# A change to a kernel

A Trainium2 kernel in Tile. Each change is traced through the code before it is run; then its result is given, and at the end why.

## The inputs

From the reference program:

~~~python
D_MODEL = 1024
BATCH = 1
SEQ = 256
DEPTH = 2
GRID_W = 64
CTX_LEN = 256
EPS = 1e-6
NEG_INF = -1e30
N_MOD = 6
D_FF = 4 * D_MODEL
ROPE_BASE = 10000.0
HY_WIDTH = D_MODEL // 2
HY_SHORT = 3
HY_EMB = 33
HY_BANDS = (HY_EMB - 1) // 2
HY_HIDDEN = 64
HY_TARGET = 1e-2
HY_FAST_PCT = 0.3
HY_SLOW_PCT = 1.5
HY_MIN_DECAY = -math.log(HY_TARGET) / HY_SLOW_PCT
HY_MAX_DECAY = -math.log(HY_TARGET) / HY_FAST_PCT
ATT_HEADS = 8
ATT_KV_HEADS = 2
ATT_GROUP = ATT_HEADS // ATT_KV_HEADS
HEAD_DIM = 64
ATT_WIDTH = ATT_HEADS * HEAD_DIM
KV_WIDTH = ATT_KV_HEADS * HEAD_DIM
WINDOW = 128
BLOCK = 128
EV_IN = 3 * HY_WIDTH + ATT_WIDTH + 2 * KV_WIDTH
EV_OUT = HY_WIDTH + ATT_WIDTH
RET_HEADS = 4
RET_DK = D_MODEL // RET_HEADS
RET_DV = 2 * RET_DK
RET_CHUNK = 128
RET_QK = RET_HEADS * RET_DK
RET_V = RET_HEADS * RET_DV
OD_IN = 2 * RET_QK + 3 * RET_V
OD_OUT = RET_V
N_EVEN = (DEPTH + 1) // 2
N_ODD = DEPTH // 2
kernel_name = 'hybrid_hyena_swa_retention_dit'
~~~

The reference program's inputs, by name, type and shape:

~~~text
x: float32 [1, 256, 1024]
c: float32 [1, 1024]
ctx: float32 [1, 256, 1024]
c_ctx: float32 [1024]
ada_w: float32 [2, 1024, 6144]
ada_b: float32 [2, 6144]
norm_mix_g: float32 [2, 1024]
norm_mlp_g: float32 [2, 1024]
mlp_w1: float32 [2, 1024, 4096]
mlp_w2: float32 [2, 4096, 1024]
ev_w_in: float32 [1, 1024, 2304]
ev_w_out: float32 [1, 1024, 1024]
hy_conv_w: float32 [1, 3, 1536]
hy_conv_b: float32 [1, 1536]
hy_w1: float32 [1, 33, 64]
hy_b1: float32 [1, 64]
hy_w2: float32 [1, 64, 64]
hy_b2: float32 [1, 64]
hy_w3: float32 [1, 64, 1024]
hy_freq: float32 [1, 64]
hy_decay: float32 [1, 2, 512]
hy_bias: float32 [1, 512]
attn_sink: float32 [1, 8]
od_w_in: float32 [1, 1024, 8192]
od_w_out: float32 [1, 2048, 1024]
ret_log_rate: float32 [1, 2, 4]
final_g: float32 [1024]
~~~

## The kernel

This version passes the check below. Parts that the changes do not touch are left out, as marked.

~~~python
import math
from contextlib import nullcontext
import numpy as np
import concourse.bass as bass
import concourse.tile as tile
from concourse import mybir
F32 = mybir.dt.float32
F32R = mybir.dt.float32r
BF16 = mybir.dt.bfloat16
AF = mybir.ActivationFunctionType
ALU = mybir.AluOpType
AX = mybir.AxisListType
P = 128
D = 1024
KT = 8
SEQ = 256
TOK = 512
D_FF = 4096
EPS = 1e-6
GRID_W = 64
HY = 512
NFREQ = 256
NEG = -1e30
TWO_PI = 2.0 * math.pi
MAGIC = 1.5 * 2.0**23
RET_HEADS = 4
MLP1_TAGS = ((("qh", "ql"), ("kh0", "kl0")), (("kh1", "kl1"), ("vh", "vl")))
PRIO = 400
NORM_PRIO = 700
START_PRIO = 2000
T2_MLP, T2_EVEN, T2_ODD = 8, 8, 6
EVEN_MORE = 1
SINE2 = 1
W_AT = 3
SLOT0 = (2, 2, 2)
SLOTS = ((1, 1, 1, 1, 1, 1), (1, 1, 1, 1, 1, 1), (1, 1, 1, 1, 1, 1), (1, 0, 1, 0, 0, 0))
SPREAD2 = 2
SH_A, SC_A, G_A, SH_M, SC_M, G_M = range(6)
PAR = {}
_n = 0
for _name, _w in (
    ("cc", 16), ("mix_g0", 8), ("mix_g1", 8), ("mlp_g0", 8), ("mlp_g1", 8), ("fin_g", 8),
    ("ada_b0", 48), ("ada_b1", 48), ("conv_w", 36), ("conv_b", 12),
    ("sink", 8), ("rate", 8), ("hy", 3),
):
    PAR[_name] = (_n, _n + _w)
    _n += _w
N_PAR = _n
CST = {}
_n = 0
for _name, _w in (("ident", 128), ("tneg", 2), ("wf", 2)):
    CST[_name] = (_n, _n + _w)
    _n += _w
N_CST = _n
def unit_list():
    u = []
    def a(name, kts, c0):
        u.append((name, tuple(kts), tuple(range(c0, c0 + 128))))
    def b(name, cols, js=range(4)):
        for j in js:
            u.append((name, (2 * j, 2 * j + 1), tuple(cols)))
    def mlp(layer):
        def w1(g):
            if g == 0:
                b(f"w1_{layer}", range(512))
            for m in range(4 if g == 0 else 0, 8):
                a(f"w1_{layer}", range(8), g * 1024 + m * 128)
        def w2(g):
            for m in range(8):
                a(f"w2_{layer}", range(8 * g, 8 * g + 8), m * 128)
        w1(0)
        for g in range(1, 4):
            w1(g)
            w2(g - 1)
        w2(3)
    iq, ik, iv = 1536, 2048, 2176
    def qcols(t):
        return [*range(iq + 64 * t, iq + 64 * t + 64), *range(iq + 64 * (4 + t), iq + 64 * (4 + t) + 64)]
    b("ev_in", [*range(ik, ik + 128), *range(iv, iv + 128), *qcols(0), *qcols(1)])
    for t in (2, 3):
        u.append(("ev_in", tuple(range(8)), tuple(qcols(t))))
    for i in range(4):
        a("ev_in", range(8), 512 + 128 * i)
        a("ev_in", range(8), 1024 + 128 * i)
    for i in range(4):
        a("ev_in", range(8), 128 * i)
    b("ev_out", range(512), (2, 3, 0, 1))
    for m in range(4, 8):
        a("ev_out", range(8), 128 * m)
    mlp(0)
    for hd in range(RET_HEADS):
        b("od_in", [*range(256 * hd, 256 * hd + 256), *range(1024 + 256 * hd, 1024 + 256 * hd + 256)])
        if 0 < hd < 3:
            od_out_units(u, hd - 1)
        for base in (2048, 4096, 6144):
            b("od_in", range(base + 512 * hd, base + 512 * hd + 512))
    od_out_units(u, 2)
    od_out_units(u, 3)
    mlp(1)
    return u
def od_out_units(u, hd):
    for mp in range(4):
        u.append(("od_out", tuple(range(4 * hd, 4 * hd + 4)), tuple(range(256 * mp, 256 * mp + 256))))
class Build:
    def __init__(self, tc, I, out, dbg=None):
        self.tc, self.nc, self.I, self.out, self.dbg = tc, tc.nc, I, out, dbg
        nc = self.nc
        self.V, self.S, self.G, self.PE = nc.vector, nc.scalar, nc.gpsimd, nc.tensor
        self.queue = []
        self.engines = {mybir.EngineType.PE, mybir.EngineType.Activation, mybir.EngineType.DVE}
        self.n_units = len(unit_list())
        self.unit_made = 0
    def dump(self, name, ap):
        if self.dbg is not None and name in self.dbg:
            self.nc.sync.dma_start(self.dbg[name], ap)
    def mm(self, o, lhsT, rhs, start, stop):
        return self.PE.matmul(o, lhsT=lhsT, rhs=rhs, start=start, stop=stop)
    def mm3(self, o, lhs, rhs, first, last):
        (lh, ll), (rh, rl) = lhs, rhs
        self.mm(o, lh, rh, first, False)
        self.mm(o, lh, rl, False, False)
        self.last_mm = self.mm(o, ll, rh, False, last).ins
    def tt(self, o, a, b, op, eng=None):
        return (eng or self.V).tensor_tensor(o, a, b, op=op)
    def lo(self, o, x, hi, eng=None):
        return self.tt(o, x, hi.bitcast(F32), ALU.subtract, eng)
    def psm(self):
        return self.ps.tile([P, 512], F32, tag="m", name="psm", bufs=3)
    def psa(self):
        return self.ps.tile([P, 512], F32, tag="a", name="psa", bufs=3)
    def four(self):
        return [self.psm(), self.psm(), self.psm(), self.psa()]
    def psd(self):
        return self.ps.tile([P, 512], F32, tag="d", name="psd", bufs=1)
    def psn(self):
        return self.ps.tile([P, 512], F32, tag="n", name="psn", bufs=1)
    def t2(self, n=512):
        return self.tmp2.tile([P, n], F32, tag="t2", name="t2", bufs=self.n_t2)
    def nq(self):
        return self.tmp.tile([P, 512], F32, tag="nq", name="nq", bufs=4)
    def raw(self, src):
        t = self.wp.tile([P, 1024], F32, tag="raw", name="raw", bufs=5)
        self.last_dma = self.nc.sync.dma_start(t, src).ins
        return t
    def unit_raw(self):
        src = self.raw(self.I["w"][self.unit_made])
        self.unit_made += 1
        return src
    def make_unit(self, src=None):
        with self.tc.high_priority(PRIO):
            src = src or self.unit_raw()
            hi = self.wp.tile([P, 1024], F32R, tag="wh", name="wh", bufs=3)
            lo = self.wp.tile([P, 1024], F32R, tag="wl", name="wl", bufs=3)
            self.S.copy(hi, src)
            self.lo(lo, src, hi)
        return hi, lo
    def make_ahead(self):
        if self.unit_made < self.n_units:
            self.queue.append(self.make_unit())
    def unit(self, ahead=2):
        while len(self.queue) < ahead and self.unit_made < self.n_units:
            self.queue.append(self.make_unit())
        return self.queue.pop(0)
    def ada_mm(self, ps, kt, j, n, rhs):
        self.PE.matmul(
            ps[32 * j : 32 * j + 32, 0:n], lhsT=self.csil[:, kt, :], rhs=rhs,
            start=kt == 0, stop=kt == 7, tile_position=(0, 32 * j),
        )
    def ada_out(self, layer, ps, n, runs):
        sb = self.tmp.tile([P, n], F32, tag="ad", name="ad", bufs=1)
# ... lines 171 to 177 left out
        for vec, kt, nk, f in runs:
            nj = nk // nb
            m = self.mod[layer][:, vec, kt : kt + nk]
            p0 = PAR[f"ada_b{layer}"][0] + 8 * vec + kt
            bias = self.par[:, p0 : p0 + nk].rearrange("p (j b) -> p j b", b=nb).unsqueeze(3).to_broadcast([P, nj, nb, 2])
            self.tt(m.rearrange("p (j b) i -> p j b i", b=nb), src[:, f // nb : f // nb + nj, :, 0:2], bias, ALU.add)
            if vec in (SC_A, SC_M):
                g0 = PAR[("mix_g" if vec == SC_A else "mlp_g") + str(layer)][0] + kt
                g = self.par[:, g0 : g0 + nk].unsqueeze(2).to_broadcast([P, nk, 2])
                self.V.scalar_tensor_tensor(m, m, 1.0, g, op0=ALU.add, op1=ALU.mult)
    def ada_first(self, fg):
        raws = []
        for c in range(4):
            raws.append(self.raw(self.I["ada0"][fg, c]))
            if c == W_AT:
                self.first_raw = self.unit_raw()
        self.last_load = self.last_dma
        ps = self.psd() if fg % 2 == 0 else self.psa()
        for c in range(4):
            for h in range(2):
                for j in range(4):
                    self.ada_mm(ps, 2 * c + h, j, P, raws[c][:, 512 * h + P * j : 512 * h + P * j + P])
            if c < 3:
                yield 1
        for _ in self.ada_out(0, ps, P, [(SH_A, 2 * fg, 2, 0), (SC_A, 2 * fg, 2, 2)]):
            yield 1
        yield 1
    def ada(self, layer, *vecs):
        ps = self.psd()
        n = 256 * len(vecs)
        for kt in range(KT):
            raws = [self.raw(self.I["ada"][layer, v, kt]) for v in vecs]
            for j in range(4):
                c = j * n
                self.ada_mm(ps, kt, j, n, raws[c // 1024][:, c % 1024 : c % 1024 + n])
            if kt == KT - 1:
                for x in self.ada_out(layer, ps, n, [(v, 0, 8, 8 * i) for i, v in enumerate(vecs)]):
                    yield x
            yield
    def ada_v(self, layer, vec, n):
        acc = [self.tmp2.tile([P, 1024], F32, tag="ac", name="ac", bufs=2) for _ in range(n)]
        for kt in range(KT):
            src = self.raw(self.I["ada"][layer, vec, kt])
            for i, a in enumerate(acc):
                c = self.csil[:, kt, i : i + 1]
                if kt:
# ... lines 224 to 228 left out
        for j in range(4):
            for i, a in enumerate(acc):
                self.PE.matmul(
                    ps[32 * j : 32 * j + 32, 0:256], lhsT=self.sel[:, i], rhs=a[:, 256 * j : 256 * j + 256],
# ... lines 233 to 237 left out
    def more(self, n=1):
        for _ in range(n):
            while self.adas:
                try:
                    if next(self.adas[0]):
                        return
                    break
                except StopIteration:
                    self.adas.pop(0)
    def all_adas(self):
        while self.adas:
            self.more()
    def square(self, kt, g):
        sq = self.nq()
        self.S.activation(sq[:, g], self.res[:, kt, g], AF.Square)
        return sq
    def sums(self, T, n):
        acc = self.nq()
        g = slice(0, T)
        first = self.square(0, g)
        for kt in range(1, n):
            sq = self.square(kt, g)
            self.tt(acc[:, g], (first if kt == 1 else acc)[:, g], sq[:, g], ALU.add)
        return acc
    def rstd(self, acc, n, g, psr):
        rs = self.rstd_first(acc, n, g)
        self.across(rs, (g.stop - g.start) // P, psr[:, g], self.nq())
        return psr[:, g]
    def rstd_first(self, acc, n, g):
        return self.inv_sqrt(self.rstd_sums(self.rstd_parts(acc, n, g), g), (g.stop - g.start) // P, D)
    def rstd_parts(self, acc, n, g):
        for kt in range(n, KT - 1):
            sq = self.square(kt, g)
            self.tt(acc[:, g], acc[:, g], sq[:, g], ALU.add)
        return [acc] + ([self.square(KT - 1, g)] if n < KT else [])
    def rstd_sums(self, parts, g, ps=None):
        nt = (g.stop - g.start) // P
        ps = self.psa() if ps is None else ps
        for i, x in enumerate(parts):
            for t in range(nt):
                ts = slice(g.start + t * P, g.start + t * P + P)
                self.mm(ps[:, 2 * t : 2 * t + 2], x[:, ts], self.ones[:, 0:2], i == 0 and t == 0, i == len(parts) - 1 and t == nt - 1)
        return ps[:, 0 : 2 * nt].rearrange("p (t x) -> p t x", x=2)[:, :, 0]
    def across(self, rs, n, ps, dg):
        self.mm(ps, self.ones, self.diagonal(rs, n, dg), True, True)
    def diagonal(self, rs, n, dg):
        dg = dg[:, : n * P]
        self.tt(
            dg.rearrange("p (t j) -> p t j", t=n),
            self.ident.unsqueeze(1).to_broadcast([P, n, P]),
            rs.unsqueeze(2).to_broadcast([P, n, P]), ALU.mult,
        )
        return dg
    def inv_sqrt(self, x, n, count, eps=EPS):
        V = self.V
        v, r, a = (self.small.tile([P, 4], F32, tag=f"nw{i}", name="nw")[:, :n] for i in range(3))
        self.S.activation(r, x, AF.Sqrt, bias=self.eps if eps else 0.0, scale=1.0 / count)
        V.tensor_scalar(v, x, 1.0 / count, eps, op0=ALU.mult, op1=ALU.add)
        V.reciprocal(r, r)
        V.scalar_tensor_tensor(a, r, -0.5, r, op0=ALU.mult, op1=ALU.mult)
        self.tt(a, a, v, ALU.mult)
        V.scalar_tensor_tensor(r, a, 1.5, r, op0=ALU.add, op1=ALU.mult)
        return r
    def modulated(self, layer, sh, sc, psr, h, kts, g):
        mod = self.mod[layer]
        parts = []
        for kt in kts:
            t = self.nq()
            for i in range(2):
                s = slice(max(g.start, SEQ * i), min(g.stop, SEQ * i + SEQ))
                if s.start < s.stop:
                    parts.append((kt, t, s, mod[:, sc, kt, i : i + 1], mod[:, sh, kt, i : i + 1]))
        for kt, t, s, a, b in parts:
            r = psr[:, s.start - g.start : s.stop - g.start]
            self.V.scalar_tensor_tensor(t[:, s], self.res[:, kt, s], a, r, op0=ALU.mult, op1=ALU.mult)
            self.last_act = self.S.activation(h[kt][0][:, s], t[:, s], AF.Identity, bias=b).ins
        for kt, t, s, a, b in parts:
            self.last_lo = self.V.scalar_tensor_tensor(h[kt][1][:, s], t[:, s], b, h[kt][0][:, s].bitcast(F32), op0=ALU.add, op1=ALU.subtract).ins
    def norm_late(self, layer, sh, sc, h, part):
        lat = slice(0, SEQ)
        mod = self.mod[layer]
        dg = self.nq()
        self.V.memset(dg[:, SEQ : SEQ + 2], 1.0 / P)
        for i, (hi, lo) in enumerate(self.h_whole):
            x, y = (z.rearrange("p (k t) -> p k t", k=4)[:, :, SEQ:] for z in (hi, lo))
            shift = mod[:, sh, 4 * i : 4 * i + 4, :]
            self.S.copy(x, shift)
            self.lo(y, shift, x)
        with self.tc.high_priority(NORM_PRIO):
            for kt in range(KT):
                r, c = self.res[:, kt, lat], mod[:, sc, kt, 0:1]
                self.S.activation(h[kt][0][:, lat], r, AF.Copy, scale=c)
                self.V.scalar_tensor_tensor(h[kt][1][:, lat], r, c, h[kt][0][:, lat].bitcast(F32), op0=ALU.mult, op1=ALU.subtract)
        acc = self.sums(SEQ, 6)
        with self.tc.manual_schedule(engines={mybir.EngineType.PE}):
            for j in range(3):
                part(j, None, (0, 1))
            sums = self.rstd_sums(self.rstd_parts(acc, 6, lat), lat, self.psd())
            part(3, None, (0, 1))
            with self.tc.high_priority(NORM_PRIO):
                self.diagonal(self.inv_sqrt(sums, 2, D), 2, dg)
            ps = self.psn()
            self.mm(ps[:, : SEQ + 2], self.ones, dg[:, : SEQ + 2], True, True)
            self.rms = self.tmp2.tile([P, SEQ + 2], F32, tag="diff", name="rms", bufs=1)
            with self.tc.high_priority(NORM_PRIO):
                self.S.copy(self.rms, ps[:, : SEQ + 2])
    def norm_proj(self, layer, sh, sc, h, part):
        lat, ctx = slice(0, SEQ), slice(SEQ, TOK)
        acc, both, late = self.begun
        prio = lambda: self.tc.high_priority(NORM_PRIO)
        def mod(g, *kts):
            with prio():
                self.modulated(layer, sh, sc, both if g is lat else other, h, kts, g)
        with self.tc.manual_schedule(engines=self.engines):
            mod(lat, 0, 1)
            late()
            part(0, lat, (0,))
            with prio():
                sums = self.rstd_sums(self.rstd_parts(acc, 6, ctx), ctx)
            part(0, lat, (1,))
            mod(lat, 2, 3)
            with prio():
                dg = self.diagonal(self.inv_sqrt(sums, 2, D), 2, self.nq())
            self.make_ahead()
            part(1, lat, (0,))
            mod(lat, 4, 5)
            with prio():
                other = self.psa()[:, ctx]
                self.mm(other, self.ones, dg, True, True)
            part(1, lat, (1,))
            mod(ctx, 0, 1)
            part(2, lat, (0, 1))
            mod(ctx, 2, 3)
            part(0, ctx, (0, 1))
            mod(ctx, 4, 5)
            self.make_ahead()
            part(1, ctx, (0, 1))
            mod(lat, 6, 7)
            part(2, ctx, (0, 1))
            mod(ctx, 6, 7)
            self.make_ahead()
            part(3, lat, (0, 1))
            part(3, ctx, (0, 1))
    def split(self, pool, tag, src, n):
        hi = pool.tile([P, n], F32R, tag=tag, name="hi")
        lo = pool.tile([P, n], F32R, tag=tag, name="lo")
        self.S.copy(hi, src)
        self.lo(lo, src, hi)
        return hi, lo
    def add_res(self, ps, layer, vec, m, g):
        for i in range(2):
            s = slice(max(g.start, SEQ * i), min(g.stop, SEQ * i + SEQ))
            if s.start < s.stop:
                r = self.res[:, m, s]
                self.V.scalar_tensor_tensor(r, ps[:, s], self.mod[layer][:, vec, m, i : i + 1], r, op0=ALU.mult, op1=ALU.add)
    def split_part(self, h, pss):
        us = {}
        def part(j, g, xs):
            if j not in us:
                us[j] = self.unit(1)
            wh, wl = us[j]
            for x in xs:
                kt = 2 * j + x
                for m in range(4):
                    c = x * 512 + m * 128
                    g = g or slice(0, SEQ + 2)
                    self.mm3(
                        pss[m][:, g], (wh[:, c : c + 128], wl[:, c : c + 128]), (h[kt][0][:, g], h[kt][1][:, g]),
                        kt == 0 and g.start == 0, kt == 7 and (g.stop == TOK or self.T == SEQ),
                    )
        return part
    def proj_k(self, h, pss, kts, first, last, u=None, x0=0, ms=range(4)):
        wh, wl = u or self.unit()
        for x, kt in enumerate(kts):
            for m in ms:
                c = (x + x0) * 512 + m * 128
                self.mm3(pss[m], (wh[:, c : c + 128], wl[:, c : c + 128]), h[kt], first and x == 0, last and x == len(kts) - 1)
    def proj_a(self, h, T, ps=None, u=None, g=None, kts=range(8)):
        ps = self.psm() if ps is None else ps
        wh, wl = u or self.unit()
        g = g or slice(0, T)
        for kt in kts:
            c = kt * 128
            self.mm3(ps[:, g], (wh[:, c : c + 128], wl[:, c : c + 128]), (h[kt][0][:, g], h[kt][1][:, g]), kt == 0, kt == 7)
        return ps
    def tail(self, h, T, layer, vec, ms):
        lat, ctx = slice(0, SEQ), slice(SEQ, TOK)
        acc = self.sums(TOK, 6)
        us = [self.unit(1) for _ in ms]
        pss = [self.psm() for _ in ms]
        both = self.psn()[:, lat]
        prio = lambda: self.tc.high_priority(NORM_PRIO)
        with self.tc.manual_schedule(engines=self.engines):
            self.proj_a(h, T, pss[0], us[0], lat)
            with prio():
                self.add_res(pss[0], layer, vec, ms[0], lat)
            self.make_ahead()
            self.proj_a(h, T, pss[1], us[1], lat)
            with prio():
                self.add_res(pss[1], layer, vec, ms[1], lat)
            self.proj_a(h, T, pss[0], us[0], ctx, kts=range(4))
            with prio():
                rs = self.rstd_first(acc, 6, lat)
                dg = self.diagonal(rs, 2, self.nq())
            self.proj_a(h, T, pss[0], us[0], ctx, kts=range(4, 8))
            self.add_res(pss[0], layer, vec, ms[0], ctx)
            self.proj_a(h, T, pss[1], us[1], ctx, kts=range(5))
            with prio():
                self.mm(both, self.ones, dg, True, True)
            self.make_ahead()
            self.proj_a(h, T, pss[1], us[1], ctx, kts=range(5, 8))
        self.begun = acc, both, lambda: self.add_res(pss[1], layer, vec, ms[1], ctx)
    def mlp(self, layer, T, spread=0, pool=None):
        tc = self.tc
        with nullcontext(pool) if pool else tc.tile_pool(name="mlp", bufs=1, reuse_waits="tile") as pool:
            if layer == 0:
                self.tmp2, self.n_t2 = pool, T2_MLP
            TW = T if layer == 0 else T + 2
            h = self.h_tiles(pool, TW)
            self.T = T
            first = self.four()
            part = self.split_part(h, first)
            if layer == 0:
                self.norm_proj(layer, SH_M, SC_M, h, part)
            else:
                self.norm_late(layer, SH_M, SC_M, h, part)
            hid = {}
            end = self.last_mm
            def evac(g, m, ps):
                if m == 0:
                    tags = [("hh", "hl")] * 2 if layer == 0 else MLP1_TAGS[g % 2]
                    hid[g] = [[pool.tile([P, 4 * T], F32R, tag=x, name="hid", bufs=1 if layer else 4) for x in pair] for pair in tags]
                hh, hl = hid[g][m // 4]
                sl = slice((m % 4) * T, (m % 4) * T + T)
                q = self.t2()
                if layer == 0:
                    r = self.t2()
                    self.S.activation(r[:, :T], ps[:, :T], AF.Relu)
                    self.tt(q[:, :T], r[:, :T], r[:, :T], ALU.mult)
                else:
                    self.tt(q[:, :TW], ps[:, :TW], self.rms, ALU.mult)
                def rest():
                    if layer:
                        self.S.activation(q[:, :T], q[:, :T], AF.Relu, bias=q[:, T : T + 1])
                        self.S.activation(q[:, :T], q[:, :T], AF.Square)
                    self.S.copy(hh[:, sl], q[:, :T])
                    self.lo(hl[:, sl], q[:, :T], hh[:, sl])
                return rest
            def w1(g):
                m0 = 0
                if g == 0:
                    m0 = 4
                    for rest in [evac(g, m, ps) for m, ps in enumerate(first)]:
                        rest()
                for m in range(m0, 8):
                    evac(g, m, self.proj_a(h, TW, self.psa() if layer and g == 0 and m < 6 else None))()
                    with self.tc.issue_after(end), self.tc.issue_after(self.last_lo):
                        self.more(spread)
            def w2(g):
                hs = []
                for kt in range(8):
                    hh, hl = hid[g][kt // 4]
                    sl = slice((kt % 4) * T, (kt % 4) * T + T)
                    hs.append((hh[:, sl], hl[:, sl]))
                if layer and g == 3:
                    self.final(hs)
# ... lines 504 to 515 left out
    def h_tiles(self, pool, T):
        h = []
        self.h_whole = []
        for i in range(2):
            hh = pool.tile([P, 4 * T], F32R, tag=f"hx{i}", name="hx")
            hl = pool.tile([P, 4 * T], F32R, tag=f"hy{i}", name="hy")
            self.h_whole.append((hh, hl))
            h += [(hh[:, j * T : j * T + T], hl[:, j * T : j * T + T]) for j in range(4)]
        return h
    def sine(self, o, ps, n, par):
        V = self.V
        fr, b = par
        a = self.t2()[: 64, :n]
        k = self.t2()[: 64, :n]
        V.tensor_scalar(a, ps, b, fr, op0=ALU.add, op1=ALU.mult)
        yield
        V.tensor_scalar(k, a, 1.0 / TWO_PI, MAGIC, op0=ALU.mult, op1=ALU.add)
        yield
        V.tensor_scalar(k, k, MAGIC, None, op0=ALU.subtract)
        yield
        c1 = 6.28125
# ... lines 537 to 544 left out
    def filter_loads(self, pool):
        nc, I = self.nc, self.I
        self.hp = pool.tile([64, 384], F32, tag="c2", name="hyp")
        nc.sync.dma_start(self.hp, I["hyp"])
        row = pool.tile([1, 1536], F32, tag="pt", name="row")
        nc.sync.dma_start(row, I["hyrow"])
        for i in range(4):
            nc.sync.dma_start(self.res[:, 2 * i : 2 * i + 2], I["x"][:, 2 * i : 2 * i + 2])
        w3 = pool.tile([64, 1024], F32, tag="pt", name="w3")
        self.filter_in = w3, row
    def start(self, pool, h):
        tc, nc, V, S, G = self.tc, self.nc, self.V, self.S, self.G
        hp, (w3, row) = self.hp, self.filter_in
        everything = slice(0, TOK)
        engines = {mybir.EngineType.PE, mybir.EngineType.Activation, mybir.EngineType.DVE}
        b1, b2, fr = (self.par[:64, PAR["hy"][0] + i : PAR["hy"][0] + i + 1] for i in range(3))
        t0 = CST["tneg"][0]
        hid = pool.tile([64, 512], F32, tag="c2", name="hid")
        dexp = pool.tile([P, 2, 2, 512], F32, tag="zt", name="dexp")
        ht = self.ht = pool.tile([P, 2, 2, 512], F32, tag="zt", name="ht")
        def steps(g, n=99):
            for _ in range(n):
                if next(g, 0) == 0:
                    break
        with tc.manual_schedule(engines=engines):
            sq = {}
            def square(kt):
                sq[kt] = self.t2()
                S.activation(sq[kt], self.res[:, kt], AF.Square)
            def add(a, b, eng=None):
                self.tt(sq[a], sq[a], sq.pop(b), ALU.add, eng)
            def table(f):
                S.activation(self.small.tile([P, 4], F32, tag="pre", name="pre")[:, 0:1], self.eps, f)
# ... lines 578 to 587 left out
            for i in range(2):
                dec.append(self.psm())
                self.mm(dec[i], self.ones[0:1, :], row[:, 512 * i : 512 * i + 512], True, True)
            sine = self.sine(hid[:, 0:256], pm1[:64, :256], 256, (fr, b1))
# ... lines 592 to 611 left out
            table(AF.Sqrt)
            ada = self.ada_first(0)
            steps(ada, 1)
            nc.sync.dma_start(w3, self.I["w3"])
            rs = self.inv_sqrt(self.rstd_sums([sq[0]], everything), 4, D)
            def hts(t):
                psh = [self.psd() if t else self.psa(), self.psa()]
                for i in range(2):
                    self.mm(psh[i], hid[:, 256 + P * t : 384 + P * t], w3[:, 512 * i : 512 * i + 512], True, True)
                for i in range(2):
                    self.tt(ht[:, t, i], psh[i], dexp[:, t, i], ALU.mult)
            steps(ada, 3)
            psr = self.psn()
            self.across(rs, 4, psr, self.t2())
            sine = self.sine(hid[:, 256:512], pm2[:64, :256], 256, (fr, b2))
            steps(sine, SINE2)
            u = self.make_unit(self.first_raw)
            steps(ada)
            for fg in range(4):
                ks = (2 * fg, 2 * fg + 1)
                for kt in ks:
                    self.modulated(0, SH_A, SC_A, psr, h, (kt,), everything)
                if fg < 3:
                    ada = self.ada_first(fg + 1)
                    steps(ada, 2)
                if fg == 0:
                    pss = self.four()
                    steps(sine)
                pk = lambda x, ms: self.proj_k(h, pss, ks[x : x + 1], fg == 0 and x == 0, fg == 3 and x == 1, u, x, ms)
                if fg == 2:
                    steps(ada, 2)
                pk(0, range(4))
                if fg == 1:
                    hts(0)
                if fg < 3:
                    v = self.make_unit(self.first_raw)
                if fg == 2:
                    steps(ada)
                    hts(1)
                    G.memset(ht[0:1, 0, 1, :], 0.0)
                    acc = None
                    for i in range(4):
                        x = self.t2()
                        S.activation(x, ht[:, i // 2, i % 2], AF.Square)
                        if i:
                            self.last_sum = self.tt(acc, acc, x, ALU.add, self.G).ins
                        else:
                            acc = x
                    self.ht_sums = acc
                pk(1, (0, 1))
                if fg < 3:
# ... lines 663 to 668 left out
    def filter_norm(self, pool):
        nc, V, S, G = self.nc, self.V, self.S, self.G
        ht = self.ht
        rs = self.inv_sqrt(self.rstd_sums([self.ht_sums], slice(0, 512), self.psd()), 4, 1, 0.0)
        yield 1
        rn = self.nq()
        psr = self.psd()
        self.across(rs, 4, psr, self.t2())
        S.copy(rn, psr)
        yield 1
        bias = self.nq()
        ps = self.psd()
        self.mm(ps, self.ones[0:1, :], self.filter_in[1][:, 1024:], True, True)
        S.copy(bias, ps)
        eo = pool.tile([P, 2, 2, 512], F32, tag="zt", name="eo")
        with self.tc.issue_after(self.last_sum):
            self.tt(eo[:, 0], ht[:, :, 0], ht[:, :, 1], ALU.add, G)
            self.tt(eo[:, 1], ht[:, :, 0], ht[:, :, 1], ALU.subtract, G)
        self.eo, self.rn, self.hybias = eo, rn, bias
    def filter(self, pool):
        nc, V, S = self.nc, self.V, self.S
# ... lines 690 to 692 left out
        self.hr = pool.tile([P, 2, 512], F32, tag="hr", name="hr")
        self.hi = pool.tile([P, 2, 512], F32, tag="hi", name="hi")
        self.hn = pool.tile([P, 512], F32, tag="hn", name="hn")
        def spec(o, tab, which, ft, real):
            ps = self.psm()
            for t in range(2):
                self.mm(ps, dft[:, tab, t, ft * 128 : ft * 128 + 128], eo[:, which, t], t == 0, t == 1)
            a = self.t2()
            self.tt(a, ps, rn, ALU.mult)
            if real:
                self.tt(a, a, bias, ALU.add)
            S.activation(o, a, AF.Copy, scale=self.cst[:, w0 + ft : w0 + ft + 1])
# ... lines 705 to 710 left out
        spec(self.hn, 1, 0, 0, True)
        t = self.t2()
        S.copy(t[0:1, :], self.hn[0:1, :])
        S.copy(self.hn, self.hr[:, 0])
        S.copy(self.hn[0:1, :], t[0:1, :])
        yield 1
    def conv(self, ps, idx, u=None):
        w0, b0 = PAR["conv_w"][0], PAR["conv_b"][0]
        w = [self.par[:, w0 + 12 * j + idx : w0 + 12 * j + idx + 1] for j in range(3)]
        u = self.t2() if u is None else u
        self.S.activation(u, ps, AF.Identity, scale=w[1], bias=self.par[:, b0 + idx : b0 + idx + 1])
        pv = ps.rearrange("p (g t) -> p g t", g=2)
        uv = u.rearrange("p (g t) -> p g t", g=2)
        self.V.scalar_tensor_tensor(uv[:, :, 1:], pv[:, :, :-1], w[0], uv[:, :, 1:], op0=ALU.mult, op1=ALU.add)
        self.V.scalar_tensor_tensor(uv[:, :, :-1], pv[:, :, 1:], w[2], uv[:, :, :-1], op0=ALU.mult, op1=ALU.add)
        return u
    def rope2d(self, ps, pool):
        return self.rope2d_of(self.rope2d_in(ps), pool)
    def rope2d_in(self, ps):
        x = self.t2()
        self.S.copy(x, ps)
        return x
    def rope2d_of(self, x, pool):
        sw = self.t2()
        lat = x[:, :SEQ]
        self.V.stream_shuffle(sw[:, :SEQ], lat, mask=[(i + 16) % 32 for i in range(32)])
        self.tt(sw[:, :SEQ], sw[:, :SEQ], self.rope[:, 1], ALU.mult)
        self.tt(lat, lat, self.rope[:, 0], ALU.mult)
        self.tt(lat, lat, sw[:, :SEQ], ALU.add)
        return self.split(pool, "c2", x, 512)
    def even(self):
        tc, nc, V, S, G, I = self.tc, self.nc, self.V, self.S, self.G, self.I
        with tc.tile_pool(name="even", bufs=1, reuse_waits="tile") as pool0:
            class Sized:
                bufs = {"c2": 10, "zt": 2, "x0": 1, "y": 4, "pt": 4}
                def tile(self, shape, dt, tag, name):
                    return pool0.tile(shape, dt, tag=tag, name=name, bufs=self.bufs.get(tag, 1))
            pool = Sized()
            self.tmp2, self.n_t2 = pool0, T2_EVEN
            self.rope = pool.tile([P, 2, SEQ], F32, tag="rope", name="rope")
            self.mask = pool.tile([P, 2, P], BF16, tag="mask", name="mask")
            self.identb = pool.tile([P, P], BF16, tag="identb", name="identb")
            self.dft_raw = pool.tile([P, 3, 2, 256], F32, tag="x0", name="dftraw")
            hy = [pool.tile([P, 2048], F32R, tag="y", name="hy") for _ in range(4)]
            cols = lambda kt: slice((kt % 4) * 512, (kt % 4) * 512 + 512)
            h = [(hy[2 * (kt // 4)][:, cols(kt)], hy[2 * (kt // 4) + 1][:, cols(kt)]) for kt in range(8)]
            everything = slice(0, TOK)
            self.filter_loads(pool)
            pss = self.start(pool, h)
            self.first_prio.close()
            with tc.issue_after(self.last_load):
                nc.sync.dma_start(self.dft_raw, I["dft"])
                nc.sync.dma_start(self.rope, I["rope2"])
                mask_f = self.t2(256)
                nc.sync.dma_start(mask_f, I["mask2"])
            V.tensor_copy(self.mask, mask_f.rearrange("p (a b) -> p a b", a=2))
# ... lines 767 to 771 left out
            vz = pool.tile([P, 4, P], F32, tag="v", name="v")
            dft = []
            later = []
            def turn(i, z):
                if not zt:
                    zt.extend(pool.tile([P, 4, 512], F32R, tag="zt", name="zt") for _ in range(2))
                pz = self.psm()
                for t in range(4):
                    self.PE.transpose(pz[:, t * P : t * P + P], z[:, t * P : t * P + P], self.ident)
                pz3 = pz.rearrange("p (t c) -> p t c", t=4)
                cs = slice(P * i, P * i + P)
                S.copy(zt[0][:, :, cs], pz3)
                self.lo(zt[1][:, :, cs], pz3, zt[0][:, :, cs])
            def item(n):
                nonlocal x0
                ps, u = self.psm(), self.unit()
                self.proj_a(h, TOK, ps, u, kts=range(4))
                yield
                self.proj_a(h, TOK, ps, u, kts=range(4, 8))
                before, later[:] = later[:], []
                if n < 10:
                    i = (n - 2) // 2
                    c = self.conv(ps, (8 if n % 2 else 4) + i, self.nq())
                    if n % 2 == 0:
                        x1[i] = c
                    else:
                        self.tt(c, x1.pop(i), c, ALU.mult)
                        later.append(lambda: turn(i, c))
                else:
                    if x0 is None:
                        x0 = pool.tile([P, 4, 512], F32, tag="x0", name="x0")
# ... lines 803 to 808 left out
            with tc.manual_schedule(engines={mybir.EngineType.PE}):
                with tc.issue_after(self.last_act):
                    k = self.rope2d(pk, pool)
                    vsb = self.t2()
                    S.copy(vsb, pv)
                    q[0] = self.rope2d(pq0, pool)
# ... lines 815 to 828 left out
                def halves():
                    for n in range(2, 14):
                        yield from item(n)
                        if n == 2:
                            yield from self.filter(pool)
                fill = halves()
                def slot(n=1):
                    for _ in range(n):
                        next(fill, 0)
# ... lines 838 to 842 left out
                for n in range(4):
                    for x in range(3):
                        heads[n][1][x]()
                        slot(SLOTS[n][2 * x])
                        if n < 3:
                            heads[n + 1][0][x]()
                        slot(SLOTS[n][2 * x + 1])
                    heads[n][2]()
                raws = [self.raw(I["dft2"][i]) for i in range(2)]
                dh, dl = (pool.tile([P, 3, 2, 256], F32R, tag="pt", name="dft") for _ in range(2))
# ... lines 853 to 861 left out
            S.activation(self.small.tile([P, 4], F32, tag="pre", name="pre"), self.last_sm, AF.Sqrt)
            Y = {}
            for g in range(2):
                yh = pool.tile([P, 2, 2, 512], F32R, tag="y", name="yh")
                yl = pool.tile([P, 2, 2, 512], F32R, tag="y", name="yl")
                Y[g] = (yh, yl)
                for ft in range(2):
                    fs = slice(ft * 128, ft * 128 + 128)
                    zz = []
                    for tab in range(2):
                        ps = self.psa()
                        for t in range(2):
                            self.mm3(ps, (dft[tab][0][:, t, fs], dft[tab][1][:, t, fs]), (zt[0][:, 2 * g + t], zt[1][:, 2 * g + t]), t == 0, t == 1)
                        zz.append(ps)
                    zr, zi = zz
                    hr, hi = self.hr[:, ft], self.hi[:, ft]
                    hr2 = hr if ft else self.hn
                    for ri, (a1, b1, a2, b2, op) in enumerate(((zr, hr, zi, hi, ALU.subtract), (zr, hi, zi, hr2, ALU.add))):
                        a, b = self.t2(), self.t2()
                        self.tt(a, a1, b1, ALU.mult)
                        self.tt(b, a2, b2, ALU.mult)
# ... lines 883 to 889 left out
            ch = pool.tile([P, 4, 512], F32R, tag="zt", name="ch")
            cl = pool.tile([P, 4, 512], F32R, tag="zt", name="cl")
            for ct in range(4):
                ps = self.psa()
                cs = slice(ct * P, ct * P + P)
                for g in range(2):
                    n = 0
                    for ft in range(2):
                        for ri in range(2):
# ... lines 899 to 903 left out
                            n += 1
                u = self.t2()
                self.tt(u, ps, x0[:, ct], ALU.mult)
                S.copy(ch[:, ct], u)
# ... lines 908 to 911 left out
            for m in range(4):
                self.add_res(pss[m], 0, G_A, m, everything)
            self.add_res(self.proj_a(cat, TOK), 0, G_A, 4, everything)
            self.add_res(self.proj_a(cat, TOK), 0, G_A, 5, everything)
            self.tail(cat, TOK, 0, G_A, (6, 7))
    def attention(self, pool, t, k, vz, cat):
        V, S = self.V, self.S
        half = [slice(64 * u, 64 * u + 64) for u in range(2)]
        e = [[], []]
        st = [[self.small.tile([P, 4], F32, tag=f"at{i}", name="at", bufs=4) for i in range(4)] for _ in range(2)]
# ... lines 922 to 939 left out
        def softmax(x, u, ps):
# ... lines 941 to 949 left out
            V.tensor_scalar(nm[:, xs], mx[:, xs], -0.125, nsink, op0=ALU.mult, op1=ALU.min)
            p = self.t2()
            for c in range(2 if x == 2 else 1):
                cs = slice(c * SEQ, c * SEQ + SEQ) if x == 2 else slice(0, 512)
                S.activation(p[:, cs], ps[:, cs], AF.Exp, bias=nm[:, x + c : x + c + 1], scale=0.125, accum_out=sm[:, x + c : x + c + 1])
            e[u].append(p)
            if x == 2:
                S.activation(es, nm, AF.Exp, bias=sink, scale=1.0)
# ... lines 958 to 964 left out
        def turn(x):
            if not turned:
                turned.extend(pool.tile([P, 6, SEQ], F32, tag="pt", name="pt") for _ in range(2))
# ... lines 968 to 982 left out
        def values():
            ps = self.psn()
            for keys, n, cols in ((range(4), 4, slice(0, SEQ)), (range(2, 4), 2, slice(SEQ, 512))):
                for i, kt in enumerate(keys):
                    for u in range(2):
                        self.PE.matmul(
                            ps[half[u], cols], lhsT=vz[:, kt, half[u]], rhs=turned[u][:, kt if n == 4 else kt + 2],
                            start=i == 0, stop=i == n - 1, tile_position=(0, 64 * u),
                        )
            cat[4 + t] = self.split(pool, "c2", ps, 512)
        return [lambda x=x: scores(x) for x in range(3)], [lambda x=x: turn(x) for x in range(3)], values
    def odd(self, stop=False):
        tc, nc, V, S, G, I = self.tc, self.nc, self.V, self.S, self.G, self.I
        with tc.tile_pool(name="odd", bufs=1, reuse_waits="tile") as pool:
            self.tmp2, self.n_t2 = pool, T2_ODD
            h = self.h_tiles(pool, TOK)
            rope = pool.tile([P, 6, SEQ], F32, tag="rope", name="rope1")
            nc.sync.dma_start(rope, I["rope1"])
            diff = pool.tile([P, 2, 512], F32, tag="diff", name="diff")
            nc.sync.dma_start(diff, I["diff"])
            tri = pool.tile([P, 2, P], F32, tag="tri", name="tri")
            nc.sync.dma_start(tri, I["tri"])
            lg = pool.tile([P, 8], F32, tag="lg", name="lg")
            r0 = PAR["rate"][0]
            banks, part = self.qk_part(h)
            self.norm_proj(1, SH_A, SC_A, h, part)
            with self.tc.issue_after(self.last_act):
                S.activation(lg, self.par[:, r0 : r0 + 8], AF.Exp)
            V.tensor_scalar(lg, lg, -1.0, None, op0=ALU.mult)
            def rot(dst, x, c, s, sign):
                pc = self.t2().rearrange("p (a b) -> p a b", a=2)
                pn = self.t2().rearrange("p (a b) -> p a b", a=2)
                cb = rope[:, c].unsqueeze(1).to_broadcast([P, 2, SEQ])
                sb = rope[:, s].unsqueeze(1).to_broadcast([P, 2, SEQ])
                self.tt(pc, x, cb, ALU.mult)
                self.tt(pn, x, sb, ALU.mult)
                for d, sg in zip(dst, sign):
                    a, b = (ALU.subtract, ALU.add) if sg > 0 else (ALU.add, ALU.subtract)
                    self.tt(d[:, 0], pc[:, 0], pn[:, 1], a)
                    self.tt(d[:, 1], pc[:, 1], pn[:, 0], b)
            def heads_qk(hd):
# ... lines 1024 to 1031 left out
                qh = pool.tile([P, 2, 2, SEQ], F32R, tag="qh", name="qh")
                ql = pool.tile([P, 2, 2, SEQ], F32R, tag="ql", name="ql")
                k = [
                    (pool.tile([P, 2, TOK], F32R, tag=f"kh{d}", name="kh"), pool.tile([P, 2, TOK], F32R, tag=f"kl{d}", name="kl"))
# ... lines 1036 to 1038 left out
                def put(hi, lo, x):
                    S.copy(hi, x)
                    self.lo(lo, x, hi)
# ... lines 1042 to 1054 left out
            def values():
# ... lines 1056 to 1064 left out
                vh = pool.tile([P, 4, 512], F32R, tag="vh", name="vh")
                vl = pool.tile([P, 4, 512], F32R, tag="vl", name="vl")
# ... lines 1067 to 1070 left out
            def scores(hd, q, k):
                out = []
                for d in range(2):
                    E = self.t2()
# ... lines 1075 to 1082 left out
                    sh = pool.tile([P, 896], F32R, tag=f"sh{d}", name="sh")
                    sl = pool.tile([P, 896], F32R, tag=f"sl{d}", name="sl")
# ... lines 1085 to 1099 left out
            def gates():
                sg = pool.tile([P, 2, 2, 512], F32, tag="sg", name="sg")
# ... lines 1102 to 1118 left out
            def outs(s, v, sg):
                for t in range(2):
                    ss = self.small.tile([P, 4], F32, tag="ss", name="ss")[:, :2]
# ... lines 1122 to 1134 left out
            def yt(sg):
                yh = pool.tile([P, 4, SEQ], F32R, tag="yh", name="yth", bufs=2)
                yl = pool.tile([P, 4, SEQ], F32R, tag="yl", name="ytl", bufs=2)
                for t in range(2):
                    ps = self.psa()
                    for b in range(4):
                        self.PE.transpose(ps[:, b * P : b * P + P], sg[:, 0, t, b * P : b * P + P], self.ident)
                    src = ps.rearrange("p (b c) -> p b c", b=4)
                    ts = slice(t * P, t * P + P)
                    S.copy(yh[:, :, ts], src)
                    self.lo(yl[:, :, ts], src, yh[:, :, ts])
                return yh, yl
            def od_out(y, mps=range(4)):
                for mp in mps:
                    wh, wl = self.unit()
                    ps = self.psa()
                    for x in range(2):
                        for b in range(4):
                            c = b * 256 + x * 128
                            self.mm3(ps[:, x * SEQ : x * SEQ + SEQ], (wh[:, c : c + 128], wl[:, c : c + 128]), (y[0][:, b], y[1][:, b]), b == 0, b == 3)
                    for x in range(2):
                        m = 2 * mp + x
                        r = self.res[:, m, :SEQ]
                        V.scalar_tensor_tensor(r, ps[:, x * SEQ : x * SEQ + SEQ], self.mod[1][:, G_A, m, 0:1], r, op0=ALU.mult, op1=ALU.add)
# ... lines 1159 to 1179 left out
    def qk_part(self, h):
        banks = [self.psm() for _ in range(3)]
        us = {}
        def part(j, g, xs):
            if j not in us:
                us[j] = self.unit(1)
            wh, wl = us[j]
            for x in xs:
                kt = 2 * j + x
                for b in (2,) if g.start else (0, 1):
                    for m in range(2):
                        c = x * 512 + (m + (2 if b else 0)) * 128
                        self.mm3(
                            banks[b][:, m * SEQ : m * SEQ + SEQ], (wh[:, c : c + 128], wl[:, c : c + 128]),
                            (h[kt][0][:, g], h[kt][1][:, g]), kt == 0 and m == 0, kt == 7 and m == 1,
                        )
        return banks, part
    def run(self, stop=None):
        tc, nc, V, S, G, I = self.tc, self.nc, self.V, self.S, self.G, self.I
        from contextlib import ExitStack
        with ExitStack() as es:
            self.keep = es.enter_context(tc.tile_pool(name="keep", bufs=1))
            self.small = es.enter_context(tc.tile_pool(name="small", bufs=2))
            self.tmp = es.enter_context(tc.tile_pool(name="tmp", bufs=1))
            self.wp = es.enter_context(tc.tile_pool(name="wp", bufs=3))
            self.ps = es.enter_context(tc.tile_pool(name="ps", bufs=4, space=bass.MemoryType.PSUM))
# ... lines 1206 to 1208 left out
            self.par = keep.tile([P, N_PAR], F32, tag="par", name="par")
            nc.sync.dma_start(self.par, I["par"])
            self.cst = keep.tile([P, N_CST], F32, tag="cst", name="cst")
            nc.sync.dma_start(self.cst, I["cst"])
            self.ident = self.cst[:, CST["ident"][0] : CST["ident"][1]]
            self.res = keep.tile([P, KT, TOK], F32, tag="res", name="res")
            self.ones = keep.tile([P, P], F32, tag="ones", name="ones")
            V.memset(self.ones, 1.0)
            self.eps = keep.tile([P, 1], F32, tag="eps", name="eps")
            V.memset(self.eps, EPS)
            self.csil = keep.tile([P, KT, 32], F32, tag="csil", name="csil")
            V.memset(self.csil, 0.0)
            self.sel = keep.tile([P, 2, 32], F32, tag="sel", name="sel")
# ... lines 1222 to 1224 left out
            self.nsink = keep.tile([P, 8], F32, tag="nsink", name="nsink")
            s0 = PAR["sink"][0]
            V.tensor_scalar(self.nsink, self.par[:, s0 : s0 + 8], -1.0, None, op0=ALU.mult)
            self.mod = [keep.tile([P, 6, KT, 2], F32, tag=f"mod{i}", name="mod") for i in range(2)]
# ... lines 1229 to 1239 left out
    def final(self, hs):
        lat = slice(0, SEQ)
# ... lines 1242 to 1244 left out
        sums = self.psd()
        def product(m):
            ps = self.proj_a(hs, SEQ)
            with self.tc.high_priority(NORM_PRIO):
                self.add_res(ps, 1, G_M, m, lat)
        def scale(m):
            with self.tc.high_priority(NORM_PRIO):
                scaled[m] = self.t2(SEQ)
                g = self.par[:, f0 + m : f0 + m + 1]
                if m < 7:
                    self.S.activation(scaled[m], self.res[:, m, lat], AF.Copy, scale=g)
                else:
                    self.V.tensor_scalar(scaled[m], self.res[:, m, lat], g, None, op0=ALU.mult)
        def turn(m):
            for t in range(2):
                c = (m % 4) * P
                self.PE.transpose(banks[t][m // 4][:, c : c + P], scaled[m][:, t * P : t * P + P], self.ident)
# ... lines 1262 to 1279 left out
        with self.tc.high_priority(NORM_PRIO):
            rs = self.inv_sqrt(sums, 2, D)
            for t in range(2):
                y = self.wp.tile([P, 1024], F32, tag="raw", name="y", bufs=5)
# ... lines 1284 to 1336 left out
def arrange(a):
    f = {}
    def feat(v):
        return np.asarray(v).reshape(-1, P).T
# ... lines 1341 to 1347 left out
    def put(name, v):
        par[:, PAR[name][0] : PAR[name][1]] = v
# ... lines 1350 to 1357 left out
    put("sink", np.tile(a["attn_sink"], (P, 1)))
    put("rate", np.tile(a["ret_log_rate"][0].reshape(1, 8), (P, 1)))
# ... lines 1360 to 1381 left out
    for n, (name, kts, cols) in enumerate(units):
# ... lines 1383 to 1390 left out
def kernel(**inputs):
# ... lines 1392 to 1395 left out
    I = {
        n: nc.dram_tensor(f"in_{n}", v.shape, mybir.dt.from_np(v.dtype), kind="ExternalInput").ap()
        for n, v in arrays.items()
    }
    out = nc.dram_tensor("out", (2, P, D), F32, kind="ExternalOutput").ap()
# ... lines 1401 to 1405 left out
~~~

## The check

Each version is built for the chip and then run in the instruction-level simulator with its race detector on. The run must end, and the outputs must be finite and agree with the reference within bounds. A version can fail by a data race, a semaphore race, a deadlock, NaN or inf, wrong values, a read of memory that it has not written, or a refusal by the build. The simulator fills memory that was never written with NaN and refuses most reads of bytes that still belong to an earlier tile. Tile gives a tile its slot at its first write; tiles of one tag take their slots in the order in which the code first writes them, while other ready work may be reordered; a deadlock over slots is found when the kernel is built.

## Change 1, to the kernel above

~~~diff
--- before.py
+++ after.py
@@ -33,7 +33,7 @@
 SINE2 = 1
 W_AT = 3
 SLOT0 = (2, 2, 2)
-SLOTS = ((1, 1, 1, 1, 1, 1), (1, 1, 1, 1, 1, 1), (1, 1, 1, 1, 1, 1), (1, 0, 1, 0, 0, 0))
+SLOTS = ((1, 1, 1, 1, 0, 2), (1, 1, 1, 1, 1, 1), (1, 1, 1, 1, 1, 1), (1, 0, 1, 0, 0, 0))
 SPREAD2 = 2
 SH_A, SC_A, G_A, SH_M, SC_M, G_M = range(6)
 PAR = {}
@@ -106,7 +106,7 @@
         self.tc, self.nc, self.I, self.out, self.dbg = tc, tc.nc, I, out, dbg
         nc = self.nc
         self.V, self.S, self.G, self.PE = nc.vector, nc.scalar, nc.gpsimd, nc.tensor
-        self.queue = []
+        self.queue, self.los = [], []
         self.engines = {mybir.EngineType.PE, mybir.EngineType.Activation, mybir.EngineType.DVE}
         self.n_units = len(unit_list())
         self.unit_made = 0
@@ -298,11 +298,11 @@
         self.tt(a, a, v, ALU.mult)
         V.scalar_tensor_tensor(r, a, 1.5, r, op0=ALU.add, op1=ALU.mult)
         return r
-    def modulated(self, layer, sh, sc, psr, h, kts, g):
+    def modulated(self, layer, sh, sc, psr, h, kts, g, new):
         mod = self.mod[layer]
         parts = []
         for kt in kts:
-            t = self.nq()
+            t = new()
             for i in range(2):
                 s = slice(max(g.start, SEQ * i), min(g.stop, SEQ * i + SEQ))
                 if s.start < s.stop:
@@ -311,8 +311,12 @@
             r = psr[:, s.start - g.start : s.stop - g.start]
             self.V.scalar_tensor_tensor(t[:, s], self.res[:, kt, s], a, r, op0=ALU.mult, op1=ALU.mult)
             self.last_act = self.S.activation(h[kt][0][:, s], t[:, s], AF.Identity, bias=b).ins
-        for kt, t, s, a, b in parts:
-            self.last_lo = self.V.scalar_tensor_tensor(h[kt][1][:, s], t[:, s], b, h[kt][0][:, s].bitcast(F32), op0=ALU.add, op1=ALU.subtract).ins
+            self.los.append((h[kt], t, s, b))
+            self.lows(2)
+    def lows(self, lag=0):
+        while len(self.los) > lag:
+            h, t, s, b = self.los.pop(0)
+            self.last_lo = self.V.scalar_tensor_tensor(h[1][:, s], t[:, s], b, h[0][:, s].bitcast(F32), op0=ALU.add, op1=ALU.subtract).ins
     def norm_late(self, layer, sh, sc, h, part):
         lat = slice(0, SEQ)
         mod = self.mod[layer]
@@ -347,20 +351,22 @@
         prio = lambda: self.tc.high_priority(NORM_PRIO)
         def mod(g, *kts):
             with prio():
-                self.modulated(layer, sh, sc, both if g is lat else other, h, kts, g)
+                self.modulated(layer, sh, sc, both if g is lat else other, h, kts, g, self.t2)
         with self.tc.manual_schedule(engines=self.engines):
             mod(lat, 0, 1)
             late()
+            with prio():
+                parts = self.rstd_parts(acc, 6, ctx)
+            mod(lat, 2, 3)
             part(0, lat, (0,))
             with prio():
-                sums = self.rstd_sums(self.rstd_parts(acc, 6, ctx), ctx)
+                sums = self.rstd_sums(parts, ctx)
             part(0, lat, (1,))
-            mod(lat, 2, 3)
             with prio():
                 dg = self.diagonal(self.inv_sqrt(sums, 2, D), 2, self.nq())
             self.make_ahead()
+            mod(lat, 4, 5)
             part(1, lat, (0,))
-            mod(lat, 4, 5)
             with prio():
                 other = self.psa()[:, ctx]
                 self.mm(other, self.ones, dg, True, True)
@@ -370,13 +376,15 @@
             mod(ctx, 2, 3)
             part(0, ctx, (0, 1))
             mod(ctx, 4, 5)
+            part(1, ctx, (0, 1))
             self.make_ahead()
-            part(1, ctx, (0, 1))
             mod(lat, 6, 7)
             part(2, ctx, (0, 1))
             mod(ctx, 6, 7)
+            part(3, lat, (0, 1))
+            with prio():
+                self.lows()
             self.make_ahead()
-            part(3, lat, (0, 1))
             part(3, ctx, (0, 1))
     def split(self, pool, tag, src, n):
         hi = pool.tile([P, n], F32R, tag=tag, name="hi")
@@ -630,7 +638,8 @@
             for fg in range(4):
                 ks = (2 * fg, 2 * fg + 1)
                 for kt in ks:
-                    self.modulated(0, SH_A, SC_A, psr, h, (kt,), everything)
+                    self.modulated(0, SH_A, SC_A, psr, h, (kt,), everything, self.nq)
+                    self.lows()
                 if fg < 3:
                     ada = self.ada_first(fg + 1)
                     steps(ada, 2)
~~~

### Trace

1. The diff, hunk by hunk.
- `SLOTS` row 0 becomes `(1, 1, 1, 1, 0, 2)`: when fill steps run around head 0's `turn(2)` and head 1's `scores(2)`.
- `__init__` adds the Python list `self.los`.
- `modulated` takes `new`. It queues each low part as `(h[kt], t, s, b)`, then calls `lows(2)`.
- `lows` writes `h[1][:, s]` from `t`, `b` and `h[0]`.
- `norm_proj` passes `self.t2` (tag t2: 8 slots in mlp 0, 6 in odd). It hoists `rstd_parts`, moves mod(lat,2,3) before part 0 and mod(lat,4,5) before part 1, and swaps `part(1, ctx)` with `make_ahead`. It adds a final `lows()` and moves the last `make_ahead`.
- `start` passes `self.nq` and calls `self.lows()` after each kt.

2. Is every low half written before a matmul reads it? A `lat` or `ctx` group of two kts gives two entries, and `lows(2)` leaves two queued.
- mod(lat,0,1): queue lat 0,1, nothing emitted.
- mod(lat,2,3): emits lat 0 and lat 1. Both `part(0, lat, ...)` calls follow and read h[0], h[1]: written.
- mod(lat,4,5): emits lat 2,3. The part(1,lat) calls follow.
- mod(ctx,0,1): emits lat 4,5, then part(2,lat).
- mod(ctx,2,3): emits ctx 0,1, then part(0,ctx).
- mod(ctx,4,5): emits ctx 2,3, then part(1,ctx).
- mod(lat,6,7): emits ctx 4,5, then part(2,ctx).
- mod(ctx,6,7): emits lat 6,7, then part(3,lat).
- `self.lows()`: emits ctx 6,7, then part(3,ctx).
Each write precedes its reader in code, so the dependency is traced. The queue ends empty, and nothing leaks into odd.

3. `start`: g is `everything`, so one kt gives two entries sharing one `t`. `lows(2)` emits nothing, since the length is at most 2, and `self.lows()` empties the list. The DVE and ACT order for that kt is the earlier one: two products and two activations, then two lows. `proj_k` reads h later. Closed.

4. Operands of the deferred instruction: `h[1][:, s]` is the low tile and `h[0][:, s].bitcast(F32)` the high tile, because `h[kt]` is the pair. `b` is the [P,1] `mod` slice. Everything is SBUF, all 128 partitions from partition 0, so the start quadrants agree. The Trainium skill's VectorE page on instructions without a wait between them names inputs starting in different quadrants as the hazard; there are none. The inner `h` of `lows` shadows nothing needed.

5. Can the t2 slots run out? Before lat 2's product, t(0) and t(1) are held. The product of kt 2 makes three, and lo(0) releases one. The product of kt 3 makes three again. The peak is three of 6 or 8. `t = new()` runs for both kts first, but a slot is taken at the first write. `self.tmp2` is set before `norm_proj` both in `mlp` layer 0 and in `odd`. Shape [P,512] fp32 and slot counts are unchanged, so there is no growth.

6. Does an earlier t2 write in a new pool wait in a cycle on tiles of the old pool? mod(lat,0,1) may wait for overlapping tiles read by the tail's matmuls. Those matmuls, through `kts=range(5, 8)`, need only work issued before the end of `tail`, the units and `dg` among it. `late()` comes after mod on DVE, but it touches only `pss[1]`, `res` and mod. No old-pool access stands behind the wait in the printed lines. The omitted `ada_v` lines and the places that drain adas are not judged.

7. nq: `parts` keeps acc and square(7) alive over mod(lat,2,3), with square(6) briefly beside them. Then comes `dg`. With modulated's tiles gone from nq, at most four are live even if the tail's dg lingers, and that one is freed by the `both` matmul already issued.

8. Hoisted statistics: `late()` adds ms[1] = 7 for ctx to `res`, and stands before `rstd_parts`, which squares kt 6 and 7. kt 6 ctx was added in `tail`. The values are the same. `sums` needs PE after part(0,lat,(0,)), which needs lo(0), which DVE has before `inv_sqrt`. `diagonal` waits on PE's sums. part(1,lat,(0,)) needs lo(2), behind diagonal and the unit's low, and PE issued sums before that part. No cycle.

9. `other` is first read by mod(ctx,0,1). PE writes it after part(1,lat,(0,)), and dg is on DVE earlier. PSUM tag a serves `first[3]` (mlp), sums and other, with three slots. `both` (psn) is last read at mod(lat,6,7), and no other psn appears between.

10. Weight slots, three each of wh and wl. Name the tail's units U0, U1; its two `make_ahead` calls make U2, U3. If the queue was otherwise empty, part 0 pops U2. `make_ahead` builds U4 in U1's slot, free after the tail. Parts 1 and 2 pop U3 and U4. part(0,ctx) finishes U2, and part(1,ctx) now finishes U3 before U5 is made in U2's slot. part(3,lat) finds 3 not in `us` and pops U5. The last `make_ahead` builds U6 in U3's slot, already done. Does moving it after part(3,lat) make `unit(1)` build anything? The queue holds U5, so no. The DMA order is still that of `unit_made`.

11. Accumulation flags. In `split_part`, start is `kt == 0 and g.start == 0`, and stop is at kt 7 with g.stop == TOK. part(0,lat) is still first and part(3,ctx) last. The Trainium skill's PSUM page says a start matmul clears the bank's bits and later ones overwrite where the bit is clear. ctx kt 0 therefore overwrites. `qk_part` keeps banks 0, 1 for lat and 2 for ctx, with start only at m == 0. The order per bank is unchanged.

12. `SLOTS` row 0: the sum is still 6, so before head 1's first turn as many fill steps have run as before. One step moves behind scores(2) of head 1. t2: six `p` tiles may be live across two heads. If a filter `spec` fell there, its `a` has two spare slots and is released by its own activation. Items with n < 10 use nq and psm for conv; their evacuation needs nothing from later PE work. Lines 803 to 808, 815 to 828, 838 to 842, most of `scores` and `turn` and parts of `start` are left out.

13. `last_act` and `last_lo`: they are set in `modulated` and `lows` before `issue_after` uses them. `last_lo` is now ctx 7's low, issued before `w1`. Python state is consistent.

14. Weighing: no fault was found. The riskiest new access is part(3,ctx) reading the lows of ctx 6,7, closed by the `self.lows()` just before it. Next is part(0,lat), closed by hoisting mod(lat,2,3). What risk remains is a slot cycle in omitted attention lines. The forecast is a pass.

Verdict before the run: it passes the check (chance of passing: 88 in 100).

### Result

The version passed the check.

## Why change 1 passed

A near version deadlocked:

~~~text
DeadlockException: Deadlock detected!
Tile raw_2919 (needed by I-2920, InstDMACopy from kernel.py::143) is waiting for a slot of tag 'raw' (without tag= or offset=, a tile's tag is its name) of pool 'wp' (bufs=5); all of that tag's slots are held by raw_2608, raw_2744, raw_2816, raw_2876, raw_2914.
Tile nq_2560 (needed by I-2562, InstTensorScalarPtr from kernel.py::312) is waiting for a slot of tag 'nq' (without tag= or offset=, a tile's tag is its name) of pool 'tmp' (bufs=4); all of that tag's slots are held by nq_2371, nq_2548, nq_2549, nq_2558.
If the tiles on a line above must be live at the same time, raise bufs= for their tag or give some of them another tag.
[cut]
~~~

From that version to this one:

~~~diff
--- before.py
+++ after.py
@@ -299,9 +299,9 @@
         V.scalar_tensor_tensor(r, a, 1.5, r, op0=ALU.add, op1=ALU.mult)
         return r
-    def modulated(self, layer, sh, sc, psr, h, kts, g):
+    def modulated(self, layer, sh, sc, psr, h, kts, g, new):
         mod = self.mod[layer]
         parts = []
         for kt in kts:
-            t = self.nq()
+            t = new()
             for i in range(2):
                 s = slice(max(g.start, SEQ * i), min(g.stop, SEQ * i + SEQ))
@@ -352,5 +352,5 @@
         def mod(g, *kts):
             with prio():
-                self.modulated(layer, sh, sc, both if g is lat else other, h, kts, g)
+                self.modulated(layer, sh, sc, both if g is lat else other, h, kts, g, self.t2)
         with self.tc.manual_schedule(engines=self.engines):
             mod(lat, 0, 1)
@@ -639,5 +639,5 @@
                 ks = (2 * fg, 2 * fg + 1)
                 for kt in ks:
-                    self.modulated(0, SH_A, SC_A, psr, h, (kt,), everything)
+                    self.modulated(0, SH_A, SC_A, psr, h, (kt,), everything, self.nq)
                     self.lows()
                 if fg < 3:
~~~

The tight place is the start of `norm_proj`. `lows(2)` keeps the first two `t` tiles alive past `mod(lat, 0, 1)`. The low of kt 0 comes only after kt 2's product, while `rstd_parts` now runs in between and leaves `acc` and `square(7)` waiting for `rstd_sums`. Those matmuls stand on PE after `part(0, lat, (0,))`, which reads the low of kt 0.

With `t = self.nq()`, `acc`, two pending `t` tiles and `square(7)` fill all of `bufs=4`. kt 2's product then needs a fifth. It waits for a slot; a pending `t` is freed only after that product, and `square(7)` only after PE passes the part that needs the missing low.

This matches the message: `nq_2560`, needed by an `InstTensorScalarPtr`, waits on `nq_2371`, `nq_2548`, `nq_2549`, `nq_2558`. That these are, in order, `acc`, the two `t` tiles and `square(7)` is likely, as it gives no roles. The blocked `raw_2919` is likely a consequence: weight work stalls behind the same wait.

`t = new()` with `self.t2` keeps it right: three `t` tiles at peak against 8 or 6 slots, while nq keeps only the statistics and `dg`. The deciding rule, that a first write waits for a free slot of its tag, comes from the message and the stated check. How a chip would behave is not run.

The trace in hindsight. The forecast was right. Steps 5, 7 and 8 decided it: a t2 peak of three, modulated's tiles gone from nq, and the low of kt 0 ahead of `inv_sqrt` on DVE. The trace never counted the alternative, four live nq tiles plus a fifth, which the near version shows. Step 12 leaned on left-out attention lines and on a guess that q for tiles 2 and 3 precedes the fill items; step 6 left `ada_v` unjudged. The pass settles both doubts about slot cycles for this build.

To carry over. When a deferred write keeps temporaries alive across other work on the same tag, count that tag's live tiles at the next first write, and check whether any release stands behind an instruction that needs the deferred write.
